# A change to a kernel

A Trainium2 kernel in raw Bass. Each change is traced through the code before it is run; then its result is given, and at the end why.

## The inputs

From the reference program:

~~~python
D_MODEL = 1024
BATCH = 1
SEQ = 1024
DEPTH = 1
DEC_BATCH = 8
DEC_SEQ = 16
PAST_LEN = 256
CHUNK = 64
N_HEADS_A = 16
HEAD_DIM = 64
D_ATT = N_HEADS_A * HEAD_DIM
D_RNN = D_MODEL
N_RNN_BLOCKS = 16
RNN_BLOCK = D_RNN // N_RNN_BLOCKS
CONV_WIDTH = 4
RGLRU_C = 8.0
N_GROUPS = 4
EXPERTS_PER_GROUP = 8
N_EXPERTS = N_GROUPS * EXPERTS_PER_GROUP
TOP_K = 2
D_EXPERT = 512
Q_BLOCK = 128
MOE_BLOCK = 128
FORGET_BIAS_INIT = 2.0
EPS = 1e-6
D_IN = 3 * D_ATT + N_HEADS_A + 2 * D_RNN
SPLITS = [D_ATT, 2 * D_ATT, 3 * D_ATT, 3 * D_ATT + N_HEADS_A, 3 * D_ATT + N_HEADS_A + D_RNN]
kernel_name = 'fox_rglru_hmoe_stream_step'
~~~

The reference program's inputs, by name, type and shape:

~~~text
x_prompt: float32 [1, 1024, 1024]
x_sample: float32 [8, 16, 1024]
cache_k: float32 [1, 8, 256, 16, 64]
cache_v: float32 [1, 8, 256, 16, 64]
cache_logf: float32 [1, 8, 256, 16]
state_conv: float32 [1, 8, 3, 1024]
state_h: float32 [1, 8, 1024]
c_prompt: float32 [1, 1024]
c_sample: float32 [8, 1024]
w_mod: float32 [1, 1024, 6144]
b_mod: float32 [1, 6144]
norm1: float32 [1, 1024]
w_in: float32 [1, 1024, 5136]
b_f: float32 [1, 16]
conv_w: float32 [1, 4, 1024]
conv_b: float32 [1, 1024]
w_r: float32 [1, 16, 64, 64]
b_r: float32 [1, 1024]
w_i: float32 [1, 16, 64, 64]
b_i: float32 [1, 1024]
rglru_lambda: float32 [1, 1024]
w_gate: float32 [1, 1024, 2048]
b_gate: float32 [1, 2048]
w_pa: float32 [1, 1024, 1024]
w_pb: float32 [1, 1024, 1024]
w_out: float32 [1, 1024, 1024]
norm2: float32 [1, 1024]
w_rg: float32 [1, 1024, 4]
b_rg: float32 [1, 4]
w_re: float32 [1, 1024, 32]
b_re: float32 [1, 32]
w1: float32 [1, 32, 1024, 512]
w3: float32 [1, 32, 1024, 512]
w2: float32 [1, 32, 512, 1024]
norm_f: float32 [1024]
~~~

## The kernel

This version passes the check below. Parts that the changes do not touch are left out, as marked.

~~~python
from contextlib import ExitStack
import concourse.bass as bass
from concourse import mybir
from concourse.alu_op_type import AluOpType as ALU
F32 = mybir.dt.float32
I32 = mybir.dt.int32
U32 = mybir.dt.uint32
F32R = mybir.dt.float32r
ACT = mybir.ActivationFunctionType
AX_X = mybir.AxisListType.X
P = 128
D = 1024
CH = D // P
SEQ = 1024
DB, DS = 8, 16
SMP = DB * DS
TOK = SEQ + SMP
# ... lines 18 to 26 left out
NE = GR * EG
# ... lines 28 to 39 left out
        self.eng, self.sem, self.base, self.n = eng, sem, 0, 0
# ... lines 41 to 47 left out
def trunk(nc, a, o):
    (y_p, y_s, k_p, v_p, lf_p, cv_p, h_p, k_s, v_s, lf_s, cv_s, h_s) = o
    with ExitStack() as ctx:
        sems = {}
        def sem(name):
            if name not in sems:
                sems[name] = nc.alloc_semaphore(name=name)
            return sems[name]
# ... lines 56 to 62 left out
        def sb(name, shape, dt=F32):
            t = ctx.enter_context(nc.sbuf_tensor(name, shape, dt))
            at[name] = nc.sbuf_base - 4 * shape[1] if dt == F32 and len(shape) == 2 else None
            return t
# ... lines 67 to 70 left out
        WR = sb("weights", [P, 8192])
# ... lines 72 to 95 left out
        ident = sb("ident", [P, P])
# ... lines 97 to 102 left out
        qTs = sb("qTs", [P, CH, SMP])
# ... lines 104 to 111 left out
        h2_d = dram("h2_d", [TOK, D])
# ... lines 113 to 115 left out
        PS = ctx.enter_context(nc.psum_tensor("PS", [P, 8, 512], F32))
        def banks(b, n, parts=P):
            return PS[0:parts, b:b + n, :].rearrange("p b n -> p (b n)")
# ... lines 119 to 288 left out
        OVER = float(4 * TOK)
        rt = taken(kTs.rearrange("p c n -> p (c n)"))
        g8, gm, em = (rt(NT, 8) for _ in range(3))
        gi, ei = (rt(2, 8).bitcast(U32) for _ in range(2))
        gif, eid = rt(2), rt(2, 2)
        lge, em32, pen = (rt(2, NE) for _ in range(3))
        rj = rt(NT, 2)
        V = rt(2, NT, 2)
# ... lines 297 to 302 stand in the diff
        OS = [rt(2, 2, NE) for _ in range(2)]
        rke = rt(2, NE)
        rt = taken(mixtmp)
        OPall = rt(2 * NT, P)
        OP = [[rt(P) for _ in range(2)] for _ in range(2)]
        Mrun = rt(2, NE)
        msk, qj, sj, slj, roj = (rt(2 * NT) for _ in range(5))
        rt = taken(mixtmp)
        ex, cmpb = rt(2 * NT, NE), rt(MORE, NE)[0:1]
        cmp9, cmp8 = rt(NE, 8), rt(2 * NT, 8)
        tot, nb, endb, startb = (rt(NE) for _ in range(4))
        mf = rt(MORE)[0:1]
        selv = view(mixtmp, 2 * NT * P, 2, 2 * NT)
        wts = sb("wts", [P, 2, NT])
        slots = sb("slots", [P, 2 * NE], U32)
        dest, rows = slots[:, 0:NE], slots[:, NE:2 * NE]
        meta = sb("meta", [1, MORE + 1], I32)
# ... lines 320 to 324 left out
        ewl = [part(f"ew_lo{u}", n, UNIT * k, 4, 512) for u, (n, _, k) in enumerate(raw_at)]
        ewh = [part(f"ew_hi{u}", n, UNIT * k, 4, 512) for u, (n, k) in enumerate(hi_at)]
        xg = [view(WR, D * j, D) for j in range(2)]
        xTh, xTl = part("xT_hi", "weights", D * 2, CH, P), part("xT_lo", "weights", D * 3, CH, P)
        yo = [view(WR, D * (4 + j), D) for j in range(2)]
# ... lines 330 to 335 stand in the diff
            if s == 0 and u < 4:
                return u, 0
            if s == NE - 1 and u >= 4:
                return u, NE - 1
            w = (u + 4) % NU
            return w, (s - 1 if w >= 4 else s + 1 if w in (2, 3) else s)
        def hidden_at(s):
            return (xTh[:, 0:DE // P, :], xTl[:, 0:DE // P, :]) if isinstance(s, int) and s == NE - 1 else (hhTh, hhTl)
# ... lines 344 to 347 left out
        x2_ps, first_ps = [banks(2 * j, 2) for j in range(3)], banks(6, 2)
# ... lines 349 to 358 left out
        copy, tt, ts, stt = nc.vector.tensor_copy, nc.vector.tensor_tensor, nc.vector.tensor_scalar, nc.vector.scalar_tensor_tensor
        act, mm, tr = nc.scalar.activation, nc.tensor.matmul, nc.tensor.transpose
        def lo_of(eng, lo, x, hi):
            return eng.tensor_tensor(lo, x, hi.bitcast(F32), ALU.subtract)
# ... lines 363 to 374 left out
        with nc.Block() as block:
# ... lines 376 to 453 left out
            def _(e):
# ... lines 455 to 463 left out
                for q in range(4):
                    rows_ = slice(32 * q, 32 * q + 32)
                    e.tensor_copy(fold[rows_, :], ident[rows_, 32 * q:32 * q + NC_]).then_inc(sem("fold"), 1)
# ... lines 467 to 475 left out
                for n in range(2):
                    for k in range(4 - 2 * n):
                        e.wait_ge(sem("wv_hi"), n * 4 + k + 1)
                        lo_of(e, wvl[n][:, 2 * k:2 * k + 2, :], wv[n][:, 2 * k:2 * k + 2, :], wvh[n][:, 2 * k:2 * k + 2, :]).then_inc(sem("wv_loP"), 1)
                e.wait_ge(sem("qk_hi"), 1)
                lo_of(e, wql, wq, wqh).then_inc(sem("qk_lo"), 1)
            @block.scalar
            def _(e):
# ... lines 484 to 494 left out
                def put_x(t):
                    e.wait_ge(sem("xn_T"), t + 1)
                    act(xT[:, :, t * P:(t + 1) * P], banks(turn_bank[t], 2).rearrange("p (c n) -> p c n", c=CH), ACT.Copy).then_inc(sem("xc_A"), 1)
# ... lines 498 to 504 left out
                def split_v(n, k):
                    e.wait_ge(sem(f"wv_in{n}{k}"), 16)
                    act(wvh[n][:, 2 * k:2 * k + 2, :], wv[n][:, 2 * k:2 * k + 2, :], ACT.Copy).then_inc(sem("wv_hi"), 1)
                def put_v(q):
                    n, t = divmod(q, NT)
                    e.wait_ge(sem("v_mm"), q + 1)
                    act(vtok[:, t, 512 * n:512 * (n + 1)], PS[:, v_bank(q), :], ACT.Copy).then_inc(sem("v_evA"), 1)
# ... lines 512 to 539 left out
                act(hTh[:, :, SEQ:TOK], h_samp.rearrange("p (c n) -> p c n", c=CH), ACT.Copy).then_inc(sem("h_hi"), 1)
# ... lines 541 to 543 left out
                act(wfh, wf, ACT.Copy).then_inc(sem("wf_hi"), 1)
# ... lines 545 to 563 left out
                for q in range(NT + 1, 2 * NT, 2):
                    put_v(q)
                    if q == NT + 3:
                        e.wait_ge(sem("w0_in"), 32)
                        act(wqh, wq, ACT.Copy).then_inc(sem("w0_hi"), 1)
                        e.wait_ge(sem("lf"), 1)
                        act(wkh, wk, ACT.Copy).then_inc(sem("w0_hi"), 1)
                    if q == NT + 5:
                        e.wait_ge(sem("clf_ps"), 1)
                        act(Fs[:, :, 0:PAST], banks(4, 4, H).rearrange("p (b n) -> p b n", b=DB), ACT.Copy).then_inc(sem("Fs_old"), 1)
                for n in range(G3):
                    e.wait_ge(sem("q0_mm"), n + 1)
                    act(qb[0][:, n * NG:(n + 1) * NG], PS[:, 4 + n, 0:NG], ACT.Copy, scale=-(HD ** -0.5)).then_inc(sem("q0_ev"), 1)
                e.wait_ge(sem("wq_in"), 16)
                act(wqh, wq, ACT.Copy).then_inc(sem("qk_hi"), 1)
            @block.vector
            def _(e):
# ... lines 581 to 586 left out
                ts(col[:, 2 * CH:], PS[:, 6, CH * NC_ + 2 * CH:CH * NC_ + 3 * CH], 1.0, None, ALU.add).then_inc(sem("col"), 1)
                nc.vector.memset(onesw, 1.0).then_inc(sem("onesw"), 1)
                def norm_tile(t):
# ... lines 590 to 592 left out
                    ts(xt[t], xt[t], rst1[:, t:t + 1], None, ALU.mult).then_inc(sem("xn_made"), 1)
                def put_x(t):
                    e.wait_ge(sem("xn_T"), t + 1)
                    copy(xT[:, :, t * P:(t + 1) * P], banks(turn_bank[t], 2).rearrange("p (c n) -> p c n", c=CH)).then_inc(sem("xc_D"), 1)
# ... lines 597 to 599 left out
                def scale_shift(m):
                    e.wait_ge(sem("col"), 2)
                    e.wait_ge(sem("mod_col"), m + 1)
                    for c in (2 * m, 2 * m + 1):
                        at_ = 256 + 2 * NC_ * c
                        ts(A1[:, c, :], PS[:, 6, at_ + NC_:at_ + 2 * NC_], col[:, 2 * CH + c:2 * CH + c + 1], col[:, c:c + 1], ALU.add, ALU.mult).then_inc(sem("ab"), 1)
                        ts(B1[:, c, :], PS[:, 6, at_:at_ + NC_], col[:, CH + c:CH + c + 1], None, ALU.add).then_inc(sem("ab"), 1)
                def put_h(k):
# ... lines 608 to 615 left out
                    ts(full, xT[:, c, cols], A1[:, c, 0:1], B1[:, c, 0:1], ALU.mult, ALU.add).then_inc(sem("h_f"), 1)
                    e.wait_ge(sem("h_f"), k + 1)
                    e.wait_ge(sem("h_hi"), k + 1)
                    lo_of(nc.vector, hTl[:, c, cols], full, hTh[:, c, cols]).then_inc(sem("h_lo"), 1)
                def split_v(n, k):
                    e.wait_ge(sem("wv_hi"), n * 4 + k + 1)
                    lo_of(nc.vector, wvl[n][:, 2 * k:2 * k + 2, :], wv[n][:, 2 * k:2 * k + 2, :], wvh[n][:, 2 * k:2 * k + 2, :]).then_inc(sem("wv_loD"), 1)
# ... lines 623 to 664 left out
                tt(h_samp4, banks(6, 2).rearrange("p (c b t) -> p c b t", c=CH, b=DB), by_batch(A1), ALU.mult).then_inc(sem("h_s"), 1)
# ... lines 666 to 669 left out
                lo_of(nc.vector, hTl[:, :, SEQ:TOK], h_samp.rearrange("p (c n) -> p c n", c=CH), hTh[:, :, SEQ:TOK]).then_inc(sem("h_lo"), 1)
                put_v(7)
                e.wait_ge(sem("wf_hi"), 1)
                lo_of(nc.vector, wfl, wf, wfh).then_inc(sem("wf_lo"), 1)
# ... lines 674 to 679 left out
                ts(lf, fz, 0.0, None, ALU.min).then_inc(sem("lf0"), 1)
# ... lines 681 to 690 left out
                ts(sp4, pT[:, :, R_LAM], -1.0, 0.0, ALU.mult, ALU.max).then_inc(sem("spd"), 1)
# ... lines 692 to 694 left out
                ts(sp8[:], sp4, -8.0, None, ALU.mult).then_inc(sem("spd"), 1)
                e.wait_ge(sem("spd"), 3)
                ts(sp4, sp4, 4.0, None, ALU.mult).then_inc(sem("sp4"), 1)
                put_v(NT + 4)
                e.wait_ge(sem("w0_hi"), 1)
                lo_of(nc.vector, wql, wq, wqh).then_inc(sem("w0_lo"), 1)
                e.wait_ge(sem("w0_hi"), 2)
                lo_of(nc.vector, wkl, wk, wkh).then_inc(sem("w0_lo"), 1)
# ... lines 703 to 713 left out
            def _(e):
# ... lines 715 to 719 left out
                tr(PS[:, 6, CH * NC_:CH * NC_ + 3 * CH], prm, ident[0:3 * CH, 0:3 * CH]).then_inc(sem("cT_ps"), 1)
# ... lines 721 to 914 left out
        with nc.Block() as block:
            @block.sync
            def _(e):
# ... lines 918 to 1019 left out
                def panels(m):
                    for k, (s, off) in enumerate((("xb_mm", W_X), ("gb_mm", W_G))):
                        if m is not None:
                            e.wait_ge(sem(s), m * 3)
                        e.dma_start(wx[k], w_in[:, :, bass.ds((0 if m is None else m) * P + off, P)]).then_inc(sem(f"wx_in{k}"), 16)
                def blocks(i, j):
                    e.wait_ge(sem(f"ri_done{j}"), i)
                    for k, nm in enumerate(("w_r", "w_i")):
                        for q in range(2):
                            e.dma_start(bw[j][q * HD:(q + 1) * HD, k, q * HD:(q + 1) * HD],
                                        a[nm][0, bass.ds((i * 2 + j) * 2 + q, 1)].rearrange("a c d -> (a c) d")).then_inc(sem(f"bw_in{j}"), 16)
# ... lines 1031 to 1100 left out
            def _(e):
                def split_qk(p, keys):
                    e.wait_ge(sem("qk_hi"), p * 2 + keys - 1)
                    lo_of(e, wkl if keys else wql, wk if keys else wq, wkh if keys else wqh).then_inc(sem("qk_lo"), 1)
# ... lines 1105 to 1188 left out
            def _(e):
# ... lines 1190 to 1263 left out
                def put_probs(b, g):
                    e.wait_ge(sem("s_tp"), 2 * b + g + 1)
                    act(PTs[b % 2][:, g, :, :], PS[:, 6, 0:3 * P].rearrange("p (k n) -> p k n", k=3), ACT.Copy).then_inc(sem("s_ptA"), 1)
                def put_values(b):
                    e.wait_ge(sem("spv"), b + 1)
                    act(osb[b % 2].rearrange("p g n -> p (g n)"), PS[:, 7, 0:256], ACT.Copy).then_inc(sem("o_ev"), 1)
                def put_o(b):
                    e.wait_ge(sem("ot2_mm"), b + 1)
                    act(oas[0:HD, :, b * DS:(b + 1) * DS], PS[0:HD, 7, 256:512].rearrange("p (c n) -> p c n", c=CH)[:, :, 0:DS], ACT.Copy).then_inc(sem("so_A"), 1)
# ... lines 1273 to 1302 left out
                def split_x(k, m):
                    e.wait_ge(sem(f"wx_in{k}"), m * 16 + 16)
                    act(wxh[k], wx[k], ACT.Copy).then_inc(sem(f"wx_hi{k}"), 1)
# ... lines 1306 to 1309 left out
                def gates(i, j):
                    m = i * 2 + j
                    e.wait_ge(sem("scan"), m)
                    for n in range(G3):
# ... lines 1314 to 1318 left out
                        act(rr[:, cols], PS[:, b, 0:NG], ACT.Sigmoid, bias=pT[:, bass.ds(m, 1), R_BR]).then_inc(sem("sig"), 1)
                        act(ii[:, cols], PS[:, b + 1, 0:NG], ACT.Sigmoid, bias=pT[:, bass.ds(m, 1), R_BI]).then_inc(sem("sig"), 1)
# ... lines 1321 to 1323 left out
                    act(Rr, rr, ACT.Exp, scale=sp8[:, bass.ds(m, 1)]).then_inc(sem("decay"), 1)
# ... lines 1325 to 1327 left out
                    act(rr, rr, ACT.Tanh, scale=sp4[:, bass.ds(m, 1)]).then_inc(sem("tanh"), 1)
                    e.wait_ge(sem("tanh"), m + 1)
                    act(rr, rr, ACT.Sqrt).then_inc(sem("root"), 1)
                def split_m(k):
                    e.wait_ge(sem(f"wm_in{mix_slot[k]}"), mix_turn[k] * 16 + 16)
                    act(wmh[mix_slot[k]], wm[mix_slot[k]], ACT.Copy).then_inc(sem(f"wm_hi{mix_slot[k]}"), 1)
                def step(new, old, more=True):
                    if new:
# ... lines 1336 to 1339 left out
                        for n in range(G3):
                            e.wait_ge(sem("xb_mm"), m * 3 + n + 1)
                            if n < 2:
                                act(xbuf[j][:, 3 + n * NG:3 + (n + 1) * NG], PS[:, n, 0:NG], ACT.Copy).then_inc(sem(f"xb_ev{j}"), 1)
                            else:
                                act(xbuf[j][:, 3 + n * NG:3 + SEQ], PS[:, n, 0:SEQ - n * NG], ACT.Copy).then_inc(sem(f"xb_ev{j}"), 1)
                                act(xbs[j][:, :, 3:3 + DS], PS[:, n, SEQ - n * NG:NG].rearrange("p (b t) -> p b t", b=DB), ACT.Copy).then_inc(sem(f"xb_ev{j}"), 1)
# ... lines 1347 to 1380 left out
                def split_oa(n):
# ... lines 1382 to 1384 left out
                    for c in range(0, CH, 2):
                        act(oah[:, c:c + 2, :], oa[:, c:c + 2, :], ACT.Copy).then_inc(sem("oa_hi"), 1)
                def split_ob(n):
# ... lines 1388 to 1392 left out
                    for c in range(0, CH, 2):
                        act(obh[:, c:c + 2, :], obT[:, c:c + 2, n * NG:(n + 1) * NG], ACT.Copy).then_inc(sem("ob_hi"), 1)
# ... lines 1395 to 1413 left out
                act(hrow, banks(6, 2, 36), ACT.Copy).then_inc(sem("hrow"), 1)
# ... lines 1415 to 1421 left out
                for k in range(2 * LEAD, len(mix_order)):
# ... lines 1423 to 1431 left out
                    if k in wo_first:
# ... lines 1433 to 1436 left out
                        act(woh[0][:, c:c + 2, :], wo[0][:, c:c + 2, :], ACT.Copy).then_inc(sem("wo0_hi"), 1)
                    if k in mt_first:
# ... lines 1439 to 1441 left out
                        act(mth[j], mt[j], ACT.Copy).then_inc(sem("mt_first_hi"), 1)
                e.wait_ge(sem("hc_out"), 64)
            @block.vector
            def _(e):
# ... lines 1446 to 1473 left out
                def norm(g, hh):
# ... lines 1475 to 1479 left out
                    ts(row, row, rl[:, u:u + 1], None, ALU.mult).then_inc(sem(f"norm{hh}"), 1)
# ... lines 1481 to 1543 left out
                def put_keys(b):
                    e.wait_ge(sem("kc_ps"), 2 * b + 2)
                    copy(kcT[b % 2][:, 4:8, 0:PAST], banks(2, 2).rearrange("p (c n) -> p c n", c=4)).then_inc(sem("kc_D"), 1)
# ... lines 1547 to 1558 left out
                def norm(b, g):
# ... lines 1560 to 1563 left out
                    ts(sS[b % 2][:, g, :], sS[b % 2][:, g, :], rl[:, q:q + 1], None, ALU.mult).then_inc(sem("s_pn"), 1)
# ... lines 1565 to 1604 left out
                def recur(i, j):
# ... lines 1606 to 1624 left out
                    copy(hc[:, bass.ds(m, 1), 0:1], hb[:, SEQ - 1:SEQ].rearrange("p (a n) -> p a n", a=1)).then_inc(sem("h_cp"), 1)
                    copy(hc[:, bass.ds(m, 1), 1:9], hb[:, SEQ:TOK].rearrange("p (a b t) -> p a b t", a=1, b=DB)[:, :, :, DS - 1]).then_inc(sem("h_cp"), 1)
                    e.wait_ge(sem(f"gb_ev{j}"), i * 3 + 3)
                    e.wait_ge(sem("scan"), m + 1)
                    tt(obT[:, bass.ds(m, 1), :], hb.rearrange("p (a n) -> p a n", a=1), gel[j].rearrange("p (a n) -> p a n", a=1), ALU.mult).then_inc(sem(f"y_made{j}"), 1)
# ... lines 1630 to 1641 left out
                def split_m(k):
                    e.wait_ge(sem(f"wm_hi{mix_slot[k]}"), mix_turn[k] + 1)
                    lo_of(nc.vector, wml[mix_slot[k]], wm[mix_slot[k]], wmh[mix_slot[k]]).then_inc(sem(f"wm_lo{mix_slot[k]}"), 1)
# ... lines 1645 to 1657 left out
                def split_oa(n):
                    for c in range(0, CH, 2):
                        e.wait_ge(sem("oa_hi"), n * 4 + c // 2 + 1)
                        lo_of(nc.vector, oal[:, c:c + 2, :], oa[:, c:c + 2, :], oah[:, c:c + 2, :]).then_inc(sem("oa_lo"), 1)
                def split_ob(n):
                    cols = slice(n * NG, (n + 1) * NG)
                    for c in range(0, CH, 2):
                        e.wait_ge(sem("ob_hi"), n * 4 + c // 2 + 1)
                        lo_of(nc.vector, obl[:, c:c + 2, cols], obT[:, c:c + 2, cols], obh[:, c:c + 2, :]).then_inc(sem("ob_lo"), 1)
# ... lines 1667 to 1675 left out
                for k in range(2 * LEAD, len(mix_order)):
# ... lines 1677 to 1685 left out
                    if k in wo_first:
                        c = wo_first[k]
                        e.wait_ge(sem("wo0_hi"), c // 2 + 1)
                        lo_of(nc.vector, wol[0][:, c:c + 2, :], wo[0][:, c:c + 2, :], woh[0][:, c:c + 2, :]).then_inc(sem("wo0_lo"), 1)
                    if k in mt_first:
                        e.wait_ge(sem("mt_first_hi"), mt_first[k] + 1)
                        lo_of(nc.vector, mtl[mt_first[k]], mt[mt_first[k]], mth[mt_first[k]]).then_inc(sem("mt_first_lo"), 1)
# ... lines 1693 to 1696 left out
            def _(e):
# ... lines 1698 to 1830 left out
                def turn_sample_probs(b, g):
# ... lines 1832 to 1836 left out
                    tr(PS[0:DS, 6, 2 * P:3 * P], sS[b % 2][:, g, PAST:LK], ident[:]).then_inc(sem("s_tp"), 1)
# ... lines 1838 to 1956 left out
        with nc.Block() as block:
            @block.sync
            def _(e):
                def rows_in(j, at):
                    e.dma_start(xo[j], cut(xp[bass.ds(at, P), :], xo[j])).then_inc(sem(f"xo_in{j}"), 16)
# ... lines 1962 to 1981 left out
                def load_units(ex_id, s, units):
                    for u in units:
                        w, n = place(u, s)
                        if not isinstance(n, int) or n:
                            e.wait_ge(sem(f"e_mm{w}"), n)
# ... lines 1987 to 1990 left out
                for b in range(DB):
                    e.dma_start(G2[1][b * DS:(b + 1) * DS], spread(mod_d[b + 1:b + 2, bass.ds(5 * D, D)], DS)).then_inc(sem("g2_in"), 16)
                e.wait_ge(sem("h2_made0"), PT_ // 2 + 2)
                load_units(slice(0, 1), 0, (2, 3))
                e.dma_start(G2[0], spread(mod_d[0:1, bass.ds(5 * D, D)])).then_inc(sem("g2_in"), 16)
# ... lines 1996 to 2004 left out
                with e.Fori(0, MORE) as i:
                    with e.If(i < more):
                        ex_id = e.value_load(meta[0:1, bass.ds(i, 1)], min_val=0, max_val=NE - 1)
                        load_units(bass.ds(ex_id, 1), i + NE, range(NU))
# ... lines 2009 to 2021 left out
            def _(e):
                def split_mt(j, n):
                    e.wait_ge(sem(f"mt_hi{j}"), n)
                    lo_of(e, mtl[j], mt[j], mth[j]).then_inc(sem(f"mt_lo{j}"), 1)
                e.iota(iotaf, [[1, P]], base=0, channel_multiplier=0, allow_small_or_imprecise_dtypes=True).then_inc(sem("iotas"), 1)
                e.iota(grp.rearrange("p (g x) -> p g x", g=GR), [[1, GR], [0, EG]], base=0, channel_multiplier=0, allow_small_or_imprecise_dtypes=True).then_inc(sem("iotas"), 1)
                e.iota(thr, [[P, 9]], base=0, channel_multiplier=0, allow_small_or_imprecise_dtypes=True).then_inc(sem("iotas"), 1)
# ... lines 2029 to 2034 stand in the diff
                    e.wait_ge(sem(f"x1_made{j}"), n + 1)
                    if n:
                        e.wait_ge(sem(f"ht_mm{j}"), n)
                        e.wait_ge(sem(f"h2_out{j}"), n * 16)
                    if t < LAST:
                        e.tensor_tensor(cut(h2[j], A2[0]), cut(x1b[:, t, :], A2[0]), A2[0], ALU.mult).then_inc(sem(f"pre{j}"), 1)
                    else:
                        e.tensor_tensor(half_of(h2[j], 0), half_of(x1b[:, t, :], 0), half_of(A2[1], 0)[:, 0, :], ALU.mult).then_inc(sem(f"pre{j}"), 1)
# ... lines 2043 to 2050 stand in the diff
                                         bounds_check=2 * TOK - 1, oob_is_err=False).then_inc(sem("yx_out" if s == NE - 1 else f"y_out{s % 2}"), 16)
                e.wait_ge(sem("h2_out0"), 16 * (PT_ // 2 + 1))
                e.wait_ge(sem("h2_out1"), 16 * (PT_ // 2))
# ... lines 2054 to 2064 stand in the diff
                scatter(NE - 1)
                count = e.alloc_register("count3")
                more = e.value_load(meta[0:1, MORE:MORE + 1], min_val=0, max_val=MORE - 1)
                with e.Fori(0, MORE) as i:
                    with e.If(i < more):
                        e.wait_ge(sem("tx_mm"), i + NE)
# ... lines 2071 to 2073 left out
                        e.indirect_dma_start(out=xg[0], out_offset=None, in_=h2_d, in_offset=bass.IndirectOffsetOnAxis(ap=gidx[:], axis=0),
                                             bounds_check=TOK - 1, oob_is_err=False).then_inc(sem("xgx_in"), 16)
# ... lines 2076 to 2078 left out
                        e.indirect_dma_start(out=y2_d, out_offset=bass.IndirectOffsetOnAxis(ap=didx[:], axis=0), in_=yo[0], in_offset=None,
                                             bounds_check=2 * TOK - 1, oob_is_err=False).then_inc(sem("yx_out"), 16)
# ... lines 2081 to 2088 left out
            def _(e):
                def split_mt(j, n):
                    e.wait_ge(sem(f"mt{j}"), n * 16)
                    act(mth[j], mt[j], ACT.Copy).then_inc(sem(f"mt_hi{j}"), 1)
                e.wait_ge(sem("wo1_in"), 16)
                for c in range(0, CH, 2):
                    act(woh[1][:, c:c + 2, :], wo[1][:, c:c + 2, :], ACT.Copy).then_inc(sem("wo_hi"), 1)
# ... lines 2096 to 2109 left out
                def send(t):
                    j, n = t % 2, t // 2
                    e.wait_ge(sem(f"h2_made{j}"), n + 1 + (t == LAST))
                    e.dma_start(h2_d[t * P:(t + 1) * P, :], h2[j]).then_inc(sem(f"h2_out{j}"), 16)
                def put_h2(t):
# ... lines 2115 to 2118 left out
                    if t == LAST:
                        act(h2T[j][:, 0:4, :], PS[:, 4, :].rearrange("p (c n) -> p c n", c=4), ACT.Copy).then_inc(sem(f"ht_D{j}"), 1)
                        e.wait_ge(sem(f"ht_mm{j}"), n + 2)
                    act(h2T[j][:, 4:8, :], PS[:, 5, :].rearrange("p (c n) -> p c n", c=4), ACT.Copy).then_inc(sem(f"ht_A{j}"), 1)
# ... lines 2123 to 2136 left out
                def split(u, s):
                    w, n = place(u, s)
                    e.wait_ge(sem(f"eu_in{w}"), n * 16 + 16)
                    if not isinstance(n, int) or n:
                        e.wait_ge(sem(f"e_mm{w}"), n)
                    act(ewh[w], ew[w], ACT.Copy).then_inc(sem(f"eu_hi{w}"), 1)
                def first_x(k):
                    e.wait_ge(sem("tx_mm" if k else "tx_half"), 1)
# ... lines 2145 to 2151 stand in the diff
                    if not isinstance(s, int) or s:
                        e.wait_ge(sem("eh"), s)
                    act(hs, PS[:, 2, :], ACT.Silu).then_inc(sem("silu"), 1)
                def put_h(s):
                    e.wait_ge(sem("eh_T"), s + 1)
                    act(hidden_at(s)[0], PS[:, 4, :].rearrange("p (c n) -> p c n", c=DE // P), ACT.Copy).then_inc(sem("hhT_A"), 1)
                def put_y(s, k):
                    j = s % 2 if isinstance(s, int) else 0
                    if k == 0 and not isinstance(s, int):
# ... lines 2161 to 2163 left out
                    w, n = place(5, s)
                    e.wait_ge(sem(f"e_mm{w}"), n + 1)
                    act(yo[j][:, 512 * k:512 * (k + 1)], PS[:, 5 + k, :], ACT.Copy).then_inc(sem("yo_A"), 1)
# ... lines 2167 to 2215 left out
                def first(t):
# ... lines 2217 to 2219 left out
                    act(first_ps, y01[0][t], ACT.Copy, scale=wts[:, 0, t:t + 1]).then_inc(sem("y0w"), 1)
# ... lines 2221 to 2239 left out
            def _(e):
                for c in range(0, CH, 2):
                    e.wait_ge(sem("wo_hi"), c // 2 + 1)
                    lo_of(nc.vector, wol[1][:, c:c + 2, :], wo[1][:, c:c + 2, :], woh[1][:, c:c + 2, :]).then_inc(sem("wo_lo"), 1)
# ... lines 2244 to 2330 left out
                def rank(t):
# ... lines 2332 to 2337 left out
                    for k in range(2):
                        ts(OP[t % 2][k], iotaf, rj[:, t, k:k + 1], None, ALU.is_equal).then_inc(sem("OP"), 1)
                e.wait_ge(sem("iotas"), 6)
# ... lines 2341 to 2352 left out
                ts(bias_b, ssq_a, 1.0 / D, eps, ALU.mult, ALU.add).then_inc(sem("bias_b"), 1)
# ... lines 2354 to 2358 left out
                choose(LAST - 1)
                choose(LAST)
                rank(LAST - 1)
                rank(LAST)
                e.wait_ge(sem("tab_mm"), NT)
# ... lines 2364 to 2372 stand in the diff
                    step(nc.vector.reciprocal(pg, pg))
                    e.wait_ge(sem("eexp"), 1)
                    step(ts(den, ed, 1.0, None, ALU.add))
                    step(nc.vector.reciprocal(den, den))
                    step(tt(wts[:, 0, :], pg, den, ALU.mult))
# ... lines 2378 to 2388 left out
                def place_rows():
# ... lines 2390 to 2392 left out
                    step(stt(out=slj, in0=qj, scalar=float(NE - 1), in1=sj, op0=ALU.add, op1=ALU.add))
# ... lines 2394 to 2403 left out
                def split(u, s):
                    w, n = place(u, s)
                    e.wait_ge(sem(f"eu_hi{w}"), n + 1)
                    lo_of(nc.vector, ewl[w], ew[w], ewh[w]).then_inc(sem(f"eu_lo{w}"), 1)
                def first_x(k):
                    e.wait_ge(sem("xT_A" if k else "xT_Ah"), 1)
                    lo_of(nc.vector, xTl[:, 4 * k:4 * k + 4, :], PS[:, k, :].rearrange("p (c n) -> p c n", c=4), xTh[:, 4 * k:4 * k + 4, :]).then_inc(sem("xT_D" if k else "xT_Dh"), 1)
                def put_x(s):
                    e.wait_ge(sem("xT_A"), s + 1)
                    lo_of(nc.vector, xTl, banks(0, 2).rearrange("p (c n) -> p c n", c=CH), xTh).then_inc(sem("xT_D"), 1)
                def gated(s):
                    w, n = place(3, s)
                    e.wait_ge(sem(f"e_mm{w}"), n + 1)
                    e.wait_ge(sem("silu"), s + 1)
                    if not isinstance(s, int) or s:
                        e.wait_ge(sem("eh_T"), s)
                    tt(hh_, hs, PS[:, 3, :], ALU.mult).then_inc(sem("eh"), 1)
                def put_h(s):
                    e.wait_ge(sem("hhT_A"), s + 1)
                    hi, lo = hidden_at(s)
                    lo_of(nc.vector, lo, PS[:, 4, :].rearrange("p (c n) -> p c n", c=DE // P), hi).then_inc(sem("hhT_D"), 1)
                def last_y():
                    w, n = place(5, NE - 1)
# ... lines 2427 to 2432 stand in the diff
                first_x(1)
                split(2, 0)
                split(3, 0)
# ... lines 2436 to 2441 stand in the diff
                        split(0, s + 1)
# ... lines 2443 to 2450 stand in the diff
                        split(3, s + 1)
                    else:
                        split(4, s)
                        put_h(s)
# ... lines 2455 to 2461 left out
                with e.Fori(0, MORE) as i:
                    with e.If(i < more):
                        s = i + NE
                        so.turn(i, 3)
                        so.did(ts(slotv, slotv, 1.0, None, ALU.add))
                        so.wait()
                        so.did(ts(msk, slj, slotv[:, 0:1], None, ALU.is_equal))
# ... lines 2469 to 2474 left out
                        ts(gidx[:], PS[:, 7, 129:130], OVER, None, ALU.add).then_inc(sem("gidx"), 1)
                        ts(didx[:], PS[:, 7, 128:129], OVER, None, ALU.add).then_inc(sem("gidx"), 1)
# ... lines 2477 to 2508 left out
            def _(e):
# ... lines 2510 to 2532 left out
                def route(t):
# ... lines 2534 to 2539 left out
                    for c in range(CH):
                        if c % 4 == 0:
                            e.wait_ge(sem(f"ht_A{j}" if c else f"ht_D{j}"), n + 1)
                        last = mm(logits_of(t), h2T[j][:, c, :], wr[:, c, :], start=c == 0, stop=c == CH - 1)
                    last.then_inc(sem(f"lg_mm{j}"), 1)
                def rank(t):
                    if t:
# ... lines 2547 to 2550 left out
                        mm(ranks_of(t), ones[:], Mrun[:, t % 2, :], start=True, stop=False)
                    e.wait_ge(sem("M"), t + 1)
                    mm(ranks_of(t), upper[:], M[:, t % 2, :], start=t == 0, stop=True).then_inc(sem("rank_mm"), 1)
                def table(t):
                    e.wait_ge(sem("OS"), t + 1)
                    e.wait_ge(sem("OP"), 2 * t + 2)
                    for k in range(2):
# ... lines 2558 to 2566 stand in the diff
                        if k:
                            last.then_inc(sem(f"out_mm{j}"), 1)
                turn_h2(0)
                for t in range(2, LAST):
                    j, n = t % 2, t // 2
# ... lines 2572 to 2574 left out
                    if t >= 3:
                        table(t - 3)
# ... lines 2577 to 2583 left out
                table(LAST - 3)
# ... lines 2585 to 2589 left out
                table(LAST - 2)
                route(LAST - 1)
                turn_h2(LAST)
                route(LAST)
                rank(LAST - 1)
                rank(LAST)
# ... lines 2596 to 2601 stand in the diff
                        e.wait_ge(sem(f"xg_in{j}"), s // 2 * 16 + 16)
                    else:
                        e.wait_ge(sem("xgx_in"), (s - (NE - 1)) * 16)
                    for c in range(CH):
                        last = tr(PS[:, c // 4, (c % 4) * P:(c % 4 + 1) * P], xg[j].rearrange("p (n c) -> p c n", c=CH)[:, c, :], ident[:])
                        if isinstance(s, int) and s == 0 and c == 3:
                            last.then_inc(sem("tx_half"), 1)
                    last.then_inc(sem("tx_mm"), 1)
                def unit(u, s, out, lh, ll, first, end):
                    w, n = place(u, s)
                    e.wait_ge(sem(f"eu_lo{w}"), n + 1)
                    for c in range(4):
                        mm(out, lh(c), ewl[w][:, c, :], start=first and c == 0, stop=False)
                        mm(out, ll(c), ewh[w][:, c, :], start=False, stop=False)
                        last = mm(out, lh(c), ewh[w][:, c, :], start=False, stop=end and c == 3)
                    last.then_inc(sem(f"e_mm{w}"), 1)
                def gate_up(s):
                    for u in range(4):
                        if isinstance(s, int) and s == 0 and u == 0:
                            e.wait_ge(sem("xT_Ah"), 1)
                            e.wait_ge(sem("xT_Dh"), 1)
                        elif u == (1 if isinstance(s, int) and s == 0 else 0):
                            e.wait_ge(sem("xT_A"), s + 1)
                            e.wait_ge(sem("xT_D"), s + 1)
                        unit(u, s, PS[:, 2 + u // 2, :], lambda c: xTh[:, 4 * (u % 2) + c, :], lambda c: xTl[:, 4 * (u % 2) + c, :], u % 2 == 0, u % 2 == 1)
                def turn_hidden(s):
                    e.wait_ge(sem("eh"), s + 1)
                    for c in range(DE // P):
                        last = tr(PS[:, 4, c * P:(c + 1) * P], hh_.rearrange("p (n c) -> p c n", c=DE // P)[:, c, :], ident[:])
                    last.then_inc(sem("eh_T"), 1)
                def down(s, units=(4, 5)):
                    hi, lo = hidden_at(s)
                    if 4 in units:
                        e.wait_ge(sem("hhT_A"), s + 1)
                        e.wait_ge(sem("hhT_D"), s + 1)
                        if not isinstance(s, int) or s:
                            e.wait_ge(sem("yo_A"), s * 2)
                    for u in units:
                        w, n = place(u, s)
                        e.wait_ge(sem(f"eu_lo{w}"), n + 1)
                        for q in range(4):
                            c, k, out = 2 * (u - 4) + q // 2, q % 2, PS[:, 5 + q % 2, :]
                            mm(out, hi[:, c, :], ewl[w][:, q, :], start=c == 0, stop=False)
                            mm(out, lo[:, c, :], ewh[w][:, q, :], start=False, stop=False)
                            last = mm(out, hi[:, c, :], ewh[w][:, q, :], start=False, stop=c == 3)
                        last.then_inc(sem(f"e_mm{w}"), 1)
                turn_rows(0, 0)
# ... lines 2649 to 2655 stand in the diff
                        down(s - 1, (4,))
                    turn_hidden(s)
                down(NE - 2, (5,))
                down(NE - 1)
                more = e.value_load(meta[0:1, MORE:MORE + 1], min_val=0, max_val=MORE - 1)
                with e.Fori(0, MORE) as i:
                    with e.If(i < more):
                        e.wait_ge(sem("OPx"), i + 1)
                        for q in range(2 * NT):
                            last = mm(PS[:, 7, 128:130], OPall[:, q, :], selv[:, :, q], start=q == 0, stop=q == 2 * NT - 1)
                        last.then_inc(sem("tabx_mm"), 1)
                        turn_rows(0, i + NE)
# ... lines 2668 to 2670 left out
                def residual(i):
# ... lines 2672 to 2674 left out
                    for k in range(2):
                        mm(x2_of(t)[:, 512 * k:512 * (k + 1)], ident[:], x1b[:, t, 512 * k:512 * (k + 1)], start=True, stop=False)
# ... lines 2677 to 2709 left out
~~~

## The check

Each version is built for the chip and then run in the instruction-level simulator with its race detector on. The run must end, and the outputs must be finite and agree with the reference within bounds. A version can fail by a data race, a semaphore race, a deadlock, NaN or inf, wrong values, a read of memory that it has not written, or a refusal by the build. The simulator fills memory that was never written with NaN and refuses most reads of bytes that still belong to an earlier tile. The race detector takes semaphore waits and drains, with what follows from them, as order. Queue order serves between TensorE's matmuls and transposes, except in the row-tile case below; on another engine it does not order a compute instruction's write after an earlier compute instruction's read, whatever the distance. It also counts as data races, when nothing orders them, two engines on one PSUM bank and 32-partition quadrant, reads included; two matmuls from different row tiles of one tiling mode into one bank and quadrant; and two Pool instructions in which different Q7 cores both read or both write the same 16 partitions, the cores being counted from each operand's start partition. A wait on an engine's compute instruction covers its earlier compute instructions. Most reads of SBUF or PSUM bytes last written under another tensor's name are refused, padding included.

## Change 1, to the kernel above

~~~diff
--- before.py
+++ after.py
@@ -297,6 +297,7 @@
         oh4, ed, den, pg = rt(NT, GR), rt(NT), rt(NT), rt(NT)
         iotaf, grp, thr = rt(P), rt(NE), rt(9)
         slotv = rt(1)
+        rowsf, quarter = rt(NE), rt(1)
         rt = taken(qTs[:].rearrange("p c n -> p (c n)"))
         E = rt(NT, 2, NE)
         M = rt(2, NE)
@@ -330,6 +331,10 @@
         hs, hh_ = view(WR, D * 6, DE), view(WR, D * 6 + DE, DE)
         hhTh, hhTl = part("hhT_hi", "weights", D * 7, DE // P, P), part("hhT_lo", "weights", D * 7 + DE, DE // P, P)
         gidx, didx = (sb(name, [P, 1], U32) for name in ("gidx", "didx"))
+        QUARTERED = 5
+        rows4 = sb("rows4", [P, NE, 4], U32)[:]
+        xg4 = [v.rearrange("p (g j c) -> p g c j", g=4, c=CH) for v in xg]
+        xT_f = qTs[:].rearrange("p c n -> p (c n)")
         def place(u, s):
             if not isinstance(s, int):
                 return u, s
@@ -2029,6 +2034,10 @@
                 for r in range(2):
                     e.iota(V[:, r], [[P, NT], [TOK * (1 - r), 2]], base=-4 * TOK, channel_multiplier=1, allow_small_or_imprecise_dtypes=True).then_inc(sem("iotas"), 1)
                 e.memset(g8, -BIG).then_inc(sem("iotas"), 1)
+                e.wait_ge(sem("iotas"), 6)
+                for q in range(4):
+                    e.memset(quarter[32 * q:32 * q + 32, :], float(q)).then_inc(sem("quarter"), 1)
+                e.wait_ge(sem("quarter"), 4)
                 e.wait_ge(sem("a2"), 2)
                 for t in range(NT):
                     j, n = t % 2, t // 2
@@ -2043,8 +2052,17 @@
                     if t + 2 < NT:
                         split_mt(j, n + 1)
                 def gather(s):
-                    e.indirect_dma_start(out=xg[s % 2], out_offset=None, in_=h2_d, in_offset=bass.IndirectOffsetOnAxis(ap=rows[:, s:s + 1], axis=0),
-                                         bounds_check=TOK - 1, oob_is_err=False).then_inc(sem(f"xg_in{s % 2}"), 16)
+                    if s < QUARTERED:
+                        e.indirect_dma_start(out=xg[s % 2], out_offset=None, in_=h2_d, in_offset=bass.IndirectOffsetOnAxis(ap=rows[:, s:s + 1], axis=0),
+                                             bounds_check=TOK - 1, oob_is_err=False).then_inc(sem(f"xg_in{s % 2}"), 16)
+                        return
+                    for g in range(4):
+                        e.indirect_dma_start(out=xg[s % 2][:, 256 * g:256 * (g + 1)], out_offset=None, in_=h2_d.rearrange("t (a n) -> (t a) n", a=4),
+                                             in_offset=bass.IndirectOffsetOnAxis(ap=rows4[:, s, g:g + 1], axis=0),
+                                             bounds_check=4 * TOK - 1, oob_is_err=False).then_inc(sem(f"xg_in{s % 2}"), 16)
+                def put_x(s):
+                    e.wait_ge(sem("xT_A"), s + 1)
+                    lo_of(e, xTl, xT_f.rearrange("p (c n) -> p c n", c=CH), xTh).then_inc(sem("xT_D"), 1)
                 def scatter(s):
                     e.wait_ge(sem("yo_A"), 2 * s + 2)
                     e.indirect_dma_start(out=y2_d, out_offset=bass.IndirectOffsetOnAxis(ap=dest[:, s:s + 1], axis=0), in_=yo[s % 2], in_offset=None,
@@ -2054,11 +2072,15 @@
                 e.wait_ge(sem("table"), 1)
                 gather(0)
                 gather(1)
-                e.wait_ge(sem("table"), 3)
+                e.wait_ge(sem("table"), 4)
+                e.wait_ge(sem("tx_mm"), 1)
+                gather(2)
                 for s in range(NE):
-                    if s + 2 < NE:
-                        e.wait_ge(sem("tx_mm"), s + 1)
-                        gather(s + 2)
+                    if s + 3 < NE:
+                        e.wait_ge(sem("tx_mm"), s + 2)
+                        gather(s + 3)
+                    if QUARTERED <= s + 1 < NE:
+                        put_x(s + 1)
                     if s >= 2:
                         scatter(s - 2)
                 scatter(NE - 2)
@@ -2145,7 +2167,12 @@
                     act(xTh[:, 4 * k:4 * k + 4, :], PS[:, k, :].rearrange("p (c n) -> p c n", c=4), ACT.Copy).then_inc(sem("xT_A" if k else "xT_Ah"), 1)
                 def put_x(s):
                     e.wait_ge(sem("tx_mm"), s + 1)
-                    act(xTh, banks(0, 2).rearrange("p (c n) -> p c n", c=CH), ACT.Copy).then_inc(sem("xT_A"), 1)
+                    turned_ = banks(0, 2)
+                    if isinstance(s, int) and s >= QUARTERED:
+                        w, n = place(3, s - 1)
+                        e.wait_ge(sem(f"e_mm{w}"), n + 1)
+                        turned_ = xT_f
+                    act(xTh, turned_.rearrange("p (c n) -> p c n", c=CH), ACT.Copy).then_inc(sem("xT_A"), 1)
                 def silu(s):
                     w, n = place(1, s)
                     e.wait_ge(sem(f"e_mm{w}"), n + 1)
@@ -2364,9 +2391,13 @@
                 ts(rows[:, 0:2], PS[:, 7, 64 + NE:64 + NE + 2], OVER, float(TOK - 1), ALU.add, ALU.min).then_inc(sem("table"), 1)
                 ts(rows[:, 2:], PS[:, 7, 64 + NE + 2:64 + 2 * NE], OVER, None, ALU.add).then_inc(sem("table"), 1)
                 ts(dest, PS[:, 7, 64:64 + NE], OVER, None, ALU.add).then_inc(sem("table"), 1)
+                ts(rowsf, PS[:, 7, 64 + NE:64 + 2 * NE], OVER, None, ALU.add).then_inc(sem("rowsf"), 1)
                 st.wait()
                 tt(oh4, g8[:, :, 0:GR], bc(gm[:, :, 0], NT, GR), ALU.subtract).then_inc(sem("gd"), 1)
                 tt(ed, em[:, :, 1], em[:, :, 0], ALU.subtract).then_inc(sem("edd"), 1)
+                e.wait_ge(sem("quarter"), 4)
+                e.wait_ge(sem("rows4_mm"), 1)
+                ts(rows4, PS[:, 7, 128:128 + 4 * NE].rearrange("p (g e) -> p e g", g=4), 4.0, quarter, ALU.mult, ALU.add).then_inc(sem("table"), 1)
                 def weigh():
                     e.wait_ge(sem("gexp"), 1)
                     step(nc.vector.reduce_sum(pg, oh4, AX_X))
@@ -2427,6 +2458,12 @@
                     e.wait_ge(sem(f"y_out{(NE - 1) % 2}"), (NE - 1) // 2 * 16)
                     e.wait_ge(sem(f"e_mm{w}"), n + 1)
                     copy(yo[(NE - 1) % 2][:, 512:], PS[:, 6, :]).then_inc(sem("yo_A"), 1)
+                def turn_rows(s):
+                    j = s % 2
+                    e.wait_ge(sem(f"xg_in{j}"), 16 * (QUARTERED - j + 1) // 2 + 64 * (s // 2 - (QUARTERED - j + 1) // 2 + 1))
+                    e.wait_ge(sem("xT_A"), s)
+                    e.wait_ge(sem("xT_D"), s)
+                    nc.vector.transpose(out=xT_f.rearrange("p (c g n) -> p g c n", c=CH, g=4), in_=xg4[j]).then_inc(sem("tx_mm"), 1)
                 split(0, 0)
                 split(1, 0)
                 first_x(0)
@@ -2436,6 +2473,9 @@
                 for s in range(NE):
                     if s:
                         put_h(s - 1)
+                    if QUARTERED <= s + 1 < NE:
+                        turn_rows(s + 1)
+                    if s:
                         split(4, s - 1)
                         split(5, s - 1)
                     if s + 1 < NE:
@@ -2443,8 +2483,9 @@
                     if s == 0:
                         split(1, 1)
                     gated(s)
+                    if s + 1 < QUARTERED:
+                        put_x(s + 1)
                     if s + 1 < NE:
-                        put_x(s + 1)
                         if s:
                             split(1, s + 1)
                         split(2, s + 1)
@@ -2558,9 +2599,14 @@
                         last = mm(PS[:, 7, 64:64 + 2 * NE], OP[t % 2][k], OS[t % 2][:, k].rearrange("p r e -> p (r e)"), start=t == 0 and k == 0, stop=t == LAST and k == 1)
                     last.then_inc(sem("tab_mm"), 1)
                 def total():
-                    e.wait_ge(sem("table"), 3)
+                    e.wait_ge(sem("rowsf"), 1)
                     e.wait_ge(sem("Mrun"), NT)
                     mm(PS[:, 7, 0:NE], ones[:], Mrun[:, NT % 2, :], start=True, stop=True).then_inc(sem("total_mm"), 1)
+                def quarters():
+                    for g in range(4):
+                        for q in range(4):
+                            last = mm(PS[32 * q:32 * q + 32, 7, 128 + NE * g:128 + NE * (g + 1)], ident[:, 32 * g:32 * g + 32], rowsf, start=True, stop=True)
+                    last.then_inc(sem("rows4_mm"), 1)
                 for j in range(2):
                     for k in range(2):
                         last = half(j, k, j == 0)
@@ -2596,6 +2642,7 @@
                 table(LAST - 1)
                 table(LAST)
                 total()
+                quarters()
                 keep_on(4)
                 def turn_rows(j, s):
                     if isinstance(s, int):
@@ -2649,7 +2696,8 @@
                 for s in range(NE):
                     gate_up(s)
                     if s + 1 < NE:
-                        turn_rows((s + 1) % 2, s + 1)
+                        if s + 1 < QUARTERED:
+                            turn_rows((s + 1) % 2, s + 1)
                         if s:
                             down(s - 1)
                     else:
~~~

### Trace

1. The hunks in order.
   - a: `rowsf`, `quarter` are taken from `kTs`, after `slotv`.
   - b: `QUARTERED = 5`, tensor `rows4` [P,32,4] U32, views `xg4` of `xg`, and `xT_f` over all of `qTs`.
   - c: Pool waits `iotas` 6, then makes four memsets of `quarter` by quadrant, semaphore `quarter` to 4.
   - d: `gather(s)` for s >= 5 becomes four quarter gathers, each +16 on `xg_in{s%2}`. Pool gets `put_x`.
   - e: Pool waits `table` 4, gathers 2 early, then gathers s+3 after `tx_mm` s+2. It calls `put_x(s+1)` from 5 on.
   - f: ScalarE `put_x` reads `xT_f` for s >= 5 in the main loop, after `e_mm` of unit 3.
   - g: VectorE writes `rowsf`, then `rows4` from bank 7 columns 128:256.
   - h: VectorE `turn_rows(s)` transposes into `xT_f`, +1 on `tx_mm`.
   - i: the VectorE loop calls it for 5 <= s+1 < 32. Its own `put_x` remains for s+1 < 5.
   - j: TensorE `total` waits `rowsf`. `quarters()` makes 16 matmuls into bank 7. TensorE `turn_rows` remains only for s+1 < 5.

2. Does the space in `kTs` suffice? With NT = 9 and NE = 32: g8, gm, em 216; gi, ei 32; gif, eid 6; lge, em32, pen 192; rj 18; V 36; oh4, ed, den, pg 63; iotaf, grp, thr 169; slotv 1. That is 733, and 33 more makes 766 floats. The declaration of `kTs` is left out; if it is shaped as `qTs` [P, CH, SMP], it has 1024. `rows4` adds 512 bytes per partition, small growth.

3. Are the `quarter` writes and reads ordered? Before the wait Pool increments `iotas` by iotaf, grp, thr, V twice and g8, which is 6, so `e.wait_ge(sem("iotas"), 6)` passes. The memsets start at partitions 0, 32, 64, 96, and different cores write different partitions. VectorE waits `quarter` 4 before reading it as a [P,1] scalar. That is closed.

4. Bank 7. VectorE reads the table columns four times, the last incrementing `rowsf`. `total` waits for that, and this wait covers the earlier three reads. Then `quarters()` follows on the TensorE queue. Its outputs are at partitions 32q with K = 128: one row tile, different column tiles, so the row-tile rule is not touched. Each matmul is start=True with no open accumulation beside it, so cleared bits hurt nothing. VectorE's next visible bank 7 read stands behind `rows4_mm` 1. Does that wait close a cycle? TensorE needs `rowsf`, already issued by VectorE, and `Mrun` NT, whose maker is left out. The printed lines show no cycle here.

5. Values of `rows4`. Output partition 32q+r, column g, e receives rowsf[32g+r, e]. `rows4` = 4·row + q, at most 4·1151+3 = 4607, equal to the bound 4·TOK−1. An empty slot holds 4608·4, out of bounds and skipped, so `xg` keeps older finite data. Gathers 0 and 1 use clamped rows, so both buffers are fully written first.

6. Layout. `xg[32q+r, 256g + 8j + c]` is feature 256q+8j+c of row 32g+r. The transpose by 32×32 blocks puts it at partition 32q+j, column c·128+32g+r. That partition is p with feature 8p+c, the same as the TensorE form `(n c) -> p c n`. The Trainium skill's VectorE page describes the VectorE transpose as independent 32×32 blocks, which is what is used. Layout is right.

7. Does `xT_f` destroy live data? It covers E (576), M (64), OS (256) and rke (64) in `qTs`. M and OS are consumed by `tab_mm`. E might be read by `place_rows`, whose body and call are left out; no finding can rest there.

8. Gather order on Pool. At the start `gather(2)` waits `tx_mm` 1, so xg[0] has been turned. Trip s=0: wait 2, gather 3. s=1: wait 3, gather 4. s=2: wait 4, gather 5 into xg[1], four DMAs. s=3: wait 5, gather 6. s=4: `tx_mm` >= 6, then gather 7. Each overwrites a buffer whose turn has been counted, since turns 0..k give `tx_mm` = k+1. Turns 0 to 4 come from TensorE, so `tx_mm` reaches 5 without a VectorE transpose.

9. What are the totals of `xg_in`? For j=1: gathers 1 and 3 give 32, and gather 5 gives 64 more, total 96. For j=0: gathers 0, 2, 4 give 48, and gather 6 makes 112.

10. What does VectorE wait for? The line is `16 * (QUARTERED - j + 1) // 2 + 64 * (s // 2 - (QUARTERED - j + 1) // 2 + 1)`. In Python the product is taken before the floor division.
   - s=6, j=0: 16·6//2 = 48; 64·(3−3+1) = 64; 112. This matches.
   - s=5, j=1: 16·5//2 = 80//2 = 40, not 16·(5//2) = 32; 64·(2−2+1) = 64; 104.
   The semaphore `xg_in1` stands at 96 when gather 5 has landed, so the wait asks for 8 more than exists.

11. Can a later increment meet 104? Only gather 7 adds to `xg_in1` next; the extra loop uses `xgx_in`. Gather 7 is issued in Pool's trip s=4 after `e.wait_ge(sem("tx_mm"), 6)`. `tx_mm` goes from 5 to 6 only by the transpose of `turn_rows(5)` on VectorE, as TensorE skips s+1 = 5 through `if s + 1 < QUARTERED`. That transpose stands behind the wait for 104. So VectorE waits for gather 7, and Pool waits for the VectorE transpose.

12. The other engines. ScalarE `put_x(5)` waits `tx_mm` 6. TensorE in `gate_up(5)` waits `xT_A` 6 and `xT_D` 6. The remaining turn waits, `xT_A` 5 and `xT_D` 5, are met by the old put_x(4). No engine can add to `xg_in1`. The hang holds on every schedule.

13. Does anything fail before trip s=4? `put_x(1)` to `put_x(4)` on VectorE keep their waits. `yo` and scatter order is unchanged for these trips: scatter(0), scatter(1) follow their `yo_A` waits. The Pool `put_x(5)` would write `xTl` only after `xT_A` 6, never reached. ScalarE's read of `xT_f` would follow `tx_mm` 6, also never reached. New operands look legal: SBUF in and out for the transpose, one PSUM input for `ts(rows4, ...)`, no PSUM operand on Pool.

14. Weighing: the miscounted wait, 104 against 96 for odd s at 5, is certain and met in the fifth trip. The possible loss of E in `qTs` would come later and depends on unseen lines. The forecast is a deadlock, with VectorE at `xg_in1` and Pool at `tx_mm`.

Verdict before the run: it deadlocks (chance of passing: 3 in 100).

### Result

The version deadlocked.

~~~text
DeadlockException: Deadlock detected!
simulate(): machine quiescent with 40 timeline(s) still parked — deadlock:
  core 0 I-13977: parked on SemWait { wait: SyncWait { sync_type: semaphore, id: 118, ant_name: Some("e_mm2"), wait_mode: sem_ge_imm, wait_value: Some(5), wait_reg: None }, receive_overhead_ns: 0 }
  core 0 I-14518: parked on SemWait { wait: SyncWait { sync_type: semaphore, id: 169, ant_name: Some("tx_mm"), wait_mode: sem_ge_imm, wait_value: Some(6), wait_reg: None }, receive_overhead_ns: 8 }
  core 0 I-15328: parked on SemWait { wait: SyncWait { sync_type: semaphore, id: 169, ant_name: Some("tx_mm"), wait_mode: sem_ge_imm, wait_value: Some(6), wait_reg: None }, receive_overhead_ns: 4 }
  core 0 I-16923: parked on SemWait { wait: SyncWait { sync_type: semaphore, id: 168, ant_name: Some("xg_in1"), wait_mode: sem_ge_imm, wait_value: Some(104), wait_reg: None }, receive_overhead_ns: 11 }
  core 0 I-18880: parked on SemWait { wait: SyncWait { sync_type: semaphore, id: 233, ant_name: Some("eu_lo2"), wait_mode: sem_ge_imm, wait_value: Some(5), wait_reg: None }, receive_overhead_ns: 29 }
[cut]
~~~

## Trying a fix

Step 10 found this: VectorE's I-16923 is parked on `xg_in1` at 104, while gathers 1, 3 and 5 bring 96. The two `tx_mm` 6 waits follow from it, as step 11 says. The message is cut after five of 40. The floor division must precede the multiplication by 16.

~~~diff
--- before.py
+++ after.py
@@ -2461,5 +2461,5 @@
                 def turn_rows(s):
                     j = s % 2
-                    e.wait_ge(sem(f"xg_in{j}"), 16 * (QUARTERED - j + 1) // 2 + 64 * (s // 2 - (QUARTERED - j + 1) // 2 + 1))
+                    e.wait_ge(sem(f"xg_in{j}"), 16 * ((QUARTERED - j + 1) // 2) + 64 * (s // 2 - (QUARTERED - j + 1) // 2 + 1))
                     e.wait_ge(sem("xT_A"), s)
                     e.wait_ge(sem("xT_D"), s)
~~~

The wait becomes 32 + 64 = 96 for s = 5 and stays 112 for s = 6; each later turn adds 64, as its four gathers do. Gather 7 follows the counted turn, so the wait stays exact. The hidden risk is `xT_f` over `E` and `rke` in `qTs`: if the unseen call of `place_rows` comes after the loop and reads them, slots beyond the first block per expert get wrong values. A pass is somewhat more likely than not. Chance of passing: 62 in 100.

The patched version passed the check.

The run confirms that 96 and 112 can be met and that the counts fit through the last quartered trip, in the simulator; the patched version was not run on a chip. The patch cures the fault: each wait equals the full count of the gathers issued up to that turn, so no order is added and no overlap given up. The forecast's doubt about `place_rows` was a guess at left-out lines; the pass shows no harm on these inputs.

## Why change 1 failed

A wait must not exceed what increments that do not depend on it can give. The rule comes from the code and the run; the Trainium skill's page on debugging hangs names unsatisfiable semaphore waits among what a kernel's hang usually indicates, so a chip should hang here too (inferred, not run). Before the change each gather gave one increment of 16, and TensorE's `s // 2 * 16 + 16` divided before it multiplied.

The trace in hindsight. The forecast was right, by the true cause. Step 10 decided it ("80//2 = 40, not 16·(5//2) = 32"), and step 11 closed the cycle through gather 7.

Step 12 is false in "TensorE in `gate_up(5)` waits `xT_A` 6": in trip s = 4 TensorE meets `down(3)` first, and unit 4 there lacks `eu_lo2` 5, because VectorE stopped before `split(4, 3)`. Step 7 is false in "M and OS are consumed by `tab_mm`": M is read by the matmul that increments `rank_mm`; of the two, only OS goes into the matmuls that `tab_mm` counts. Step 1 is too wide in "TensorE `turn_rows` remains only for s+1 < 5": that holds in the main loop, but the extra loop keeps `turn_rows(0, i + NE)`, which comes after the hang and changes nothing in step 11.

Steps 2, 4 and 7 rested partly on left-out lines. The doubt about E in `qTs` is settled for the simulator on these inputs, since the patched version keeps that overlay and passes.

To carry over. When a wait's count is computed by an expression, evaluate it in Python's order for each semaphore, first where the increments change, and compare it with the sum of the increments that can come without that wait having passed.
